# A change to a kernel

A Trainium2 kernel in raw Bass. Each change is traced through the code before it is run; then its result is given, and at the end why.

## The inputs

From the reference program:

~~~python
D_MODEL = 1024
BATCH = 1
SEQ = 256
DEPTH = 1
GLA_HEADS = 4
GLA_DK = 128
GLA_DV = 256
GLA_RANK = 16
GLA_TAU = 16.0
GLA_CHUNK = 64
GLA_QK = GLA_HEADS * GLA_DK
GLA_V = GLA_HEADS * GLA_DV
SGU_GROUPS = 8
SGU_CH = D_MODEL // SGU_GROUPS
SGU_W = SGU_GROUPS * SGU_CH
SGU_CHUNK = 128
PEER_HEADS = 8
PEER_NKEYS = 128
PEER_NEXP = PEER_NKEYS * PEER_NKEYS
PEER_DQ = 256
PEER_TOPK = 16
PEER_BLOCK = 128
EPS = 1e-6
IN_SIZES = (GLA_QK, GLA_QK, GLA_V, GLA_V, GLA_RANK, SGU_W, SGU_W, D_MODEL, D_MODEL)
IN_WIDTH = sum(IN_SIZES)
IN_SPLITS = [int(s) for s in np.cumsum(IN_SIZES)[:-1]]
DEPTH_2 = 2
GRID_W = 64
CTX_LEN = 256
ROPE_THETA = 10000.0
Q_BLOCK = 128
MLA_HEADS = 4
MLA_Q_RANK = 256
MLA_KV_RANK = 128
MLA_NOPE = 64
MLA_ROPE = 32
MLA_V = 64
DIFF_HEADS = 4
DIFF_QK = 32
DIFF_V = 2 * DIFF_QK
GQA_HEADS = 8
GQA_KV_HEADS = 2
GQA_DIM = 64
GQA_GROUP = GQA_HEADS // GQA_KV_HEADS
MIX_WIDTH = MLA_HEADS * MLA_V + DIFF_HEADS * DIFF_V + GQA_HEADS * GQA_DIM
def setup_inputs(seed=0):
    out = dict(first_inputs(seed))
    for name, value in second_inputs(seed + 1).items():
        if name != "x":
            out[name + "_2"] = value
    return out
def setup_inputs(seed=0):
    import zlib
    import numpy as np
    out = dict(_drawn_inputs(seed))
    spreads = {}
    factors = {'b_ada': 4.124,
     'norm1_w': 8.0,
     'w_alpha_up': 2.741,
     'b_alpha': 8.0,
     'gla_norm_w': 8.0,
     'sgu_ln_w': 8.0,
     'sgu_ln_b': 8.0,
     'sgu_b': 8.0,
     'norm2_w': 8.0,
     'peer_w_q': 8.0,
     'peer_keys1': 8.0,
     'peer_keys2': 8.0,
     'peer_down': 8.0,
     'peer_up': 8.0,
     'final_norm_w': 2.899,
     'g_attn_pre_2': 2.919,
     'g_mla_q_2': 8.0,
     'g_mla_kv_2': 6.572,
     'lambda_q2_2': 4.18,
     'lambda_k2_2': 7.059,
     'g_diff_sub_2': 24.616,
     'g_gqa_q_2': 8.0,
     'g_gqa_k_2': 8.0,
     'g_ffn_post_2': 2.893,
     'g_attn_post_2': 4.615,
     'lambda_q1_2': 8.0,
     'lambda_k1_2': 8.0}
    for name, (base, spread) in spreads.items():
        noise = np.random.default_rng([zlib.crc32(name.encode()), seed]).standard_normal(out[name].shape)
        drawn = base * np.exp(spread * noise) if base else spread * noise
        out[name] = __import__('jax').numpy.asarray(drawn.astype(out[name].dtype))
    for name, factor in factors.items():
        out[name] = (out[name] * factor).astype(out[name].dtype)
    return out
~~~

## The kernel

This version passes the check below. Parts that the changes do not touch are left out, as marked.

~~~python
from contextlib import ExitStack
import numpy as np
import concourse.bass as bass
from concourse import mybir
ALU = mybir.AluOpType
ACT = mybir.ActivationFunctionType
AX = mybir.AxisListType
F32 = mybir.dt.float32
F32R = mybir.dt.float32r
U32 = mybir.dt.uint32
P = 128
EPS = 1e-6
D = 1024
# ... lines 14 to 19 left out
NF = 22
# ... lines 21 to 38 left out
class Points:
    def __init__(self):
        self.known, self.bank, self.counting = {}, {}, True
# ... lines 42 to 49 left out
    def up(self, name, by, keys):
        sem = self.sem(name)
        self.count[name] += by
        for k in keys:
            self.known[k] = (name, self.count[name])
        return sem, by
    def at(self, *key):
        return self.known.get(key, ("start", 1)) if self.counting else self.known[key]
class Engine:
    def __init__(self, e, name, points):
        self.e, self.name, self.points = e, name, points
        self.stage, self.own, self.passed = "start", None, {}
    def wait_ge(self, *at):
        for p in at:
            if p is not None and self.passed.get(p[0], 0) < p[1]:
                self.passed[p[0]] = p[1]
                self.e.wait_ge(self.points.sem(p[0]), p[1])
    def up(self, *keys):
        name = self.name + "_" + self.stage
        sem, by = self.points.up(name, 1, keys)
        self.own = (name, self.points.count[name])
        return sem, by
# ... lines 72 to 82 left out
def chunk_keys(step):
# ... lines 84 to 104 left out
    if kind == "fh":
        return [("ffn", a[0], 2 * a[2] + a[3], (0, 1024))]
    if kind == "fy":
        return [("ffd", a[0], a[2], (0, 1024))]
    return []
def ada_steps(m, blocks):
    return [("ada", m, b) for b in blocks]
def qkv_steps(l, s, full):
    t = (l, s, "a")
    out = [("nT", t, i, k) for i in range(2) for k in range(2)]
    out += [("pj", l, s, 7)] + [("pj", l, s, 0)] * full + [("scl", l, s, "k")] + [("scl", l, s, "q")] * full
    out += [("pj", l, s, j) for j in ((4, 5, 6) if full else (6,))]
    out += [("lr1", l, s, "k"), ("lr2", l, s, "k", 0), ("lr2", l, s, "k", 1), ("kpe", l, s), ("gn", l, s)]
    out += [("tr", l, s, "ka", i) for i in range(2)] + [("pj", l, s, 3)]
    if full:
        out += [("lr1", l, s, "q"), ("lr2", l, s, "q", 0), ("lr2", l, s, "q", 1), ("qpe", l, s)]
    out += [("tr", l, s, n, i) for n in (("kk", "pg", "qa") if full else ("kk",)) for i in range(2)]
    out += [("pj", l, s, j) for j in ((1, 2) if full else (2,))]
    return out + [("rd", l, s)] + [("tr", l, s, "pd", i) for i in range(2)]
def qkv_diff_first(l, s):
    t = (l, s, "a")
    first = [("nT", t, i, k) for i in range(2) for k in range(2)] + [("pj", l, s, 1), ("pj", l, s, 2), ("rd", l, s)]
    first += [("pj", l, s, 3)] + [("tr", l, s, "pd", i) for i in range(2)]
    rest = [("pj", l, s, 7), ("pj", l, s, 0), ("scl", l, s, "k"), ("scl", l, s, "q")]
    rest += [("pj", l, s, 4), ("lr1", l, s, "k"), ("pj", l, s, 5), ("lr2", l, s, "k", 0), ("lr2", l, s, "k", 1), ("kpe", l, s)]
    rest += [("lr1", l, s, "q"), ("pj", l, s, 6), ("gn", l, s)]
    rest += [("tr", l, s, "ka", i) for i in range(2)] + [("lr2", l, s, "q", i) for i in range(2)] + [("qpe", l, s)]
    return first, rest + [("tr", l, s, n, i) for n in ("qa", "kk", "pg") for i in range(2)]
# ... lines 133 to 138 left out
def attend_steps(l, s):
    out = []
    for n in range(48):
        out += [("as", l, s, n)] * (n < 40) + [("nm", l, s, n - 2)] * (2 <= n < 42)
        if 4 <= n < 44 and UNITS[n - 4][3]:
            out.append(("at", l, s, n - 4))
        if 6 <= n < 46 and UNITS[n - 6][2:] == (1, 1):
            out.append(("av", l, s, head_of(n - 6)))
        if 8 <= n < 48 and UNITS[n - 8][2:] == (1, 1) and UNITS[n - 8][0] != 1 and UNITS[n - 8][1] % 2:
            out.append(("ao", l, s, head_of(n - 8) // 2 - 2))
        out += [("df_a", l, s)] * (n == 24) + [("df_b", l, s)] * (n == 27) + [("dT", l, s)] * (n == 30)
    return out
def out_steps(l, s):
    return ([("gB", l, s, "a", h) for h in range(2)] + [("op", l, s, j) for j in range(4)] +
            [("an_a", l, s, "a"), ("an_b", l, s, "a")])
def pre_steps(l, s):
    t = (l, s, "f")
    out = [("norm_k", t), ("norm_b", t)] + [("nT", t, i, k) for i in range(2) for k in range(2)]
    return out + [("gB", l, s, "f", h) for h in range(2)]
def ffn_steps(l, s):
    out = []
    for j in range(NF + LAG):
        out += [("fh", l, s, j, 0)] * (j < NF) + [("fz", l, s, j - 1)] * (1 <= j <= NF)
        out += [("fh", l, s, j, 1), ("fs", l, s, j)] * (j < NF) + [("fy", l, s, j - LAG)] * (j >= LAG)
    return out + [("fo", l, s), ("an_a", l, s, "f"), ("an_b", l, s, "f")]
COST = {"nT": 0.5, "pj": 5.8, "lr1": 0.6, "lr2": 1.0, "tr": 0.6, "as": 1.0, "at": 0.5, "av": 1.5,
        "gB": 0.6, "op": 5.8, "fh": 2.9, "fy": 2.8, "pd": 2.9, "pu": 2.8, "scl": 0.5, "gn": 2.0, "rd": 1.0,
        "norm_a": 3.0, "norm_b": 4.0, "norm_k": 3.0, "an_a": 3.0, "an_b": 4.0, "peer_out": 3.0, "ada": 1.5}
def weave(a, b):
    cost = lambda steps: [COST.get(s[0], 0.3) for s in steps]
    ca, cb = cost(a), cost(b)
    ta, tb = sum(ca), sum(cb)
    out, i, j, da, db = [], 0, 0, 0.0, 0.0
    while i < len(a) or j < len(b):
        if j == len(b) or (i < len(a) and da / ta <= db / tb):
            out.append(a[i])
            da += ca[i]
            i += 1
        else:
            out.append(b[j])
            db += cb[j]
            j += 1
    return out
def make_plan():
# ... lines 183 to 189 stand in the diff
    plan += [("qk", j) for j in range(4)] + [("z",)]
    mix = []
    for j in range(4):
        mix += [("v", j), ("decay", j)]
    mix += [("sv", 0), ("decay", 4), ("sv", 1), ("decay", 5), ("sv", 2), ("sv", 3)]
    mix += [("ktT", i) for i in range(2)] + [("su", 0), ("ln", 0)] + [("AT", i) for i in range(2)]
    mix += [("S", 0, 0), ("S", 0, 1), ("su", 1), ("ln", 1), ("S", 1, 0), ("S", 1, 1), ("su", 2), ("ln", 2)]
    mix += [("S", 2, 0), ("S", 2, 1), ("su", 3), ("ln", 3)]
# ... lines 198 to 201 left out
    for step in mix:
        plan.append(step)
        if step[0] in among:
            n = among[step[0]][step[1]]
            plan, fill = plan + fill[:n], fill[n:]
    plan += fill + [("merge", 0), ("merge", 1)] + [("gB1", h) for h in range(2)]
    plan += [("mT", i, h) for i in range(2) for h in range(2)] + [("wout", j) for j in range(4)]
# ... lines 209 to 212 left out
    def soon(k, parts=4):
        got, early[:] = early[:k * parts], early[k * parts:]
        return got
    plan += [("top_in",), ("norm_a", "h2"), ("norm_b", "h2")]
    plan += [("nT", "h2", i, k) for i in range(2) for k in range(2)]
    for h in range(8):
        plan += [("wq", h)] + [("t16", h - 1, 0)] * (h > 0) + soon(1, 2) + [("t16", h - 1, 1)] * (h > 0) + soon(1, 2)
        plan += [("sc", h)]
    plan += soon(1) + [("t16", 7, 0)] + soon(1) + [("t16", 7, 1), ("IF",)]
    for i in range(2):
        plan += [("cand", i)] + soon(2)
        for q in range(4):
            plan += [("top2", i, q)] + soon(3 if q < 3 else 2)
        for q, tiles in enumerate((2, 2, 2, 2, 1, 1)):
            plan += [("pick", i, q)] + soon(tiles)
        plan += [("selT", i)]
    rest, n = len(early), 0
    plan += [("oh", 0), ("oh", 1), ("oh", 2)]
    for t in range(128):
        plan += [("g", t)] + [("oh", t + 3)] * (t + 3 < 128)
        while n < rest and (n + 1) * 128 <= (t + 1) * rest:
            plan += soon(1, 1)
# ... lines 235 to 238 left out
    for k in range(P + LAG):
        kept = k < NA
        peer += tile("pl", k + 2, k + 2 < NA) + tile("pd", k, NA <= k < P)
        peer += tile("pm", k + 1, k + 1 < NA) + tile("ph", k - 1, NA < k <= P)
        peer += tile("pu", k - LAG, k >= LAG)
        peer += tile("ph", k, kept) + tile("pm", k, NA <= k < P)
        peer += [("sil2", 0)] * (k == 2) + [("sil3", 0)] * (k == 6)
        peer += take(k >= 10 and (k % 5 == 0 if k < NA else k > 102 or k % 2 == 0))
    cut = peer.index(("pd", 102))
    ctx = [("c_in",), ("gB2", 0), ("gB2", 1), ("lam",), ("norm_a", (0, 1, "a")), ("norm_b", (0, 1, "a"))]
    ctx += qkv_steps(0, 1, True)
    peer += late + [("mods", 0, "f")]
# ... lines 251 to 260 stand in the diff
    plan += chain[:1] + kv1[4:5] + chain[1:2] + kv1[5:6] + chain[2:3] + kv1[6:7] + chain[3:] + kv1[7:-2] + first[:5]
    plan += kv1[-2:] + first[5:]
    rows = attend_steps(1, 0)
    mla = rows.index(("as", 1, 0, 16))
    plan += weave(others, rows[:mla]) + rows[mla:]
    return plan + out_steps(1, 0) + pre_steps(1, 0) + ffn_steps(1, 0) + [("done",)]
SEQ = [NA - 2, NA - 1] + list(range(NA - 2)) + list(range(NA, P))
PLAN = make_plan()
ORDER, CHUNKS = [], {}
# ... lines 270 to 276 left out
def program(nc, dram, out_d, xs_d, as_d, T):
    with ExitStack() as st:
# ... lines 279 to 281 left out
        def v2(ap, a):
            return ap.rearrange("p (a b) -> p a b", a=a)
# ... lines 284 to 290 left out
        R = sb("R", 28672)
# ... lines 292 to 315 left out
        def ps(*key):
            return bk[T.bank.get(key, 0)][:, :]
        def stat(off, n, s=0):
            return ST[:, 160 * s + off:160 * s + off + n]
# ... lines 320 to 331 left out
        mods = {}
# ... lines 333 to 354 left out
        S = [room(1024) for _ in range(3)]
# ... lines 356 to 381 left out
        LX = [v2(R[:, 0:2048], 2), v2(R[:, 2048:4096], 2)]
# ... lines 383 to 403 left out
        QS = {}
# ... lines 405 to 446 left out
        def turned_after(l, s, n):
            if n == "pd":
                return T.at("pd", l, s) if s == 0 else T.at("out", ("pj", l, s, 2))
            if n == "qa":
                return T.at("qa", l, s) if s == 0 else T.at("out", ("lr2", l, s, "q", 1))
# ... lines 452 to 454 left out
        def score_in(l, s, n):
            kind, h, i, u = UNITS[n]
            q, kv, c = QS[(l, s)], kv_of(l, s), slice(i * P, (i + 1) * P)
            if kind == 0:
                return q["QM3"][0:96, h, c], [v[0][0:96, h] for v in kv]
            if kind == 1:
                d = 2 * h + u
                r = slice(32 * (d % 4), 32 * (d % 4) + 32)
                return q["QD3"][r, d // 4, c], [v[1][r, d // 4] for v in kv]
            r = slice(64 * (h % 2), 64 * (h % 2) + 64)
# ... lines 465 to 468 left out
        def weights_t(l, s, g):
            nk = 2 if s else 4
            return QS[(l, s)]["PT"][g % 2][:, 0:256 * nk].rearrange("p (k t) -> p k t", k=nk)
        def block_of(p):
            return p if p < 2 else p + 2
        NORM = {
            "h1": dict(x3=X3, xn=big, ht=ht, A=AB[:, 0:8], B=MOD[:, 0:8], s=0),
            "h2": dict(x3=X3, xn=xn2, ht=ht2, A=AB[:, 16:24], B=MOD[:, 24:32], s=0),
            "fin": dict(x3=LX[0], xn=yb, ht=None, s=0),
        }
        for l, s in ((0, 0), (0, 1), (1, 0), (1, 1)):
            m, q = mods[(l, s)], QS[(l, s)]
            NORM[(l, s, "a")] = dict(x3=LX[s], xn=q["xn"], ht=q["hT"], A=m["A"], B=m["B"], s=s)
            if (l, s) != (1, 1):
                NORM[(l, s, "f")] = dict(x3=LX[s], xn=q["oY"], ht=q["junk"], A=m["FA"], B=m["FB"], s=s)
        def ss_of(t):
            s = NORM[t]["s"]
            known = ("norm_k", t) in CHUNKS
            return stat(6 if known else 0, 2, s), stat(2, 2, s), stat(4, 2, s)
# ... lines 488 to 497 left out
        def hid_act(key):
# ... lines 499 to 503 left out
            return QS[key[:2]]["junk"][:, (n % 3) * 256:(n % 3) * 256 + 256]
        block = st.enter_context(nc.Block())
        @block.sync
        def sync_program(e):
            sp = Engine(e, "sp", T)
            for n, key in enumerate(ORDER):
                if n >= NRAW:
                    if IS_SPLIT[n - NRAW]:
                        sp.wait_ge(T.at("hi", n - NRAW), T.at("lo", n - NRAW))
# ... lines 513 to 521 stand in the diff
            def load(name, out, in_):
                e.dma_start(out, in_).then_inc(*T.up("d_" + name, 16, [(name,)]))
            def power(out, a, n, *key):
                pool.wait_ge(T.at("rs_a", *key))
                e.tensor_tensor(out, a, con["half"][:, 0:n], ALU.pow).then_inc(*pool.up(("rs_p",) + key))
            def mask(ap, pattern, start, cm, *keys):
                e.affine_select(out=ap, in_=ap, compare_op=ALU.is_ge, fill=0.0, base=start, pattern=pattern,
                                channel_multiplier=cm).then_inc(*pool.up(*keys))
            def sil():
# ... lines 531 to 534 left out
            def sil2(l):
# ... lines 536 to 538 left out
                else:
                    pool.wait_ge(T.at("out", ("dT", 0, 0)))
                load(f"crow2_{l}", crow2, dram["rows"][5760:7808].partition_broadcast(P))
# ... lines 542 to 544 left out
            def mix_in():
                pool.wait_ge(T.at("A1"))
                for name, d, at in (("gws", gws, 0), ("lnw", lnw, 1024), ("lnb", lnb, 2048)):
                    load(name, d, dram["rows"][at:at + 1024].partition_broadcast(P))
                load("sgw", sgw, dram["sgw"][:, :])
                e.memset(msk, 1.0).then_inc(*pool.up())
                pool.wait_ge(pool.own)
                e.memset(msk.rearrange("p (a b) -> p a b", b=64)[:, :, 0:1], 0.0).then_inc(*pool.up(("msk",)))
# ... lines 553 to 560 left out
            def ln(n):
                if n == 1:
                    power(stat(12, 2), stat(10, 2), 2, "ln")
            def on():
                power(stat(24, 8), stat(16, 8), 8, "on")
            def top_in():
                pool.wait_ge(T.at("x1", 3), T.at("full", ("wout", 3)))
                load("keys", keys, dram["keys"][:, :])
                e.dma_start(xs_d[:, :], X).then_inc(*T.up("d_xs", 16, [("saved",)]))
            def c_in():
                pool.wait_ge(T.at("mul", ("peer", 99)), T.at("saved"))
                load("x3", R[:, 0:2048], xs_d[:, :])
                load("xc", LX[1], dram["ctx"].rearrange("b (i p) d -> p (b i) d", p=P))
                load("srow", srow, dram["rows"][4096:4736].partition_broadcast(P))
                load("fn", fn, dram["rows"][3072:4096].partition_broadcast(P))
            def nT(t, i, k):
                if (i, k) == (1, 1) and t[2:] == ("a",):
                    l, s = t[:2]
                    q = QS[(l, s)]
# ... lines 580 to 583 left out
            def scl(l, s, n):
                off = 56 if n == "k" else 62
                power(stat(off + 2, 2, s), stat(off, 2, s), 2, "scl", l, s, n)
            def gn(l, s):
                n = 2 * (10 - QS[(l, s)]["n0"])
                power(stat(88, n, s), stat(68, n, s), n, "gn", l, s)
            def an_a(l, s, k):
                power(stat(10, 2, s), stat(8, 2, s), 2, "an", l, s, k)
            def df_a(l, s):
                power(stat(144, 8, s), stat(136, 8, s), 8, "diff", l, s)
            steps = {"sil": sil, "sil2": sil2, "norm_a": norm, "norm_k": norm, "mix_in": mix_in, "AT": at_, "ln": ln, "on": on,
                     "top_in": top_in, "c_in": c_in, "nT": nT, "scl": scl, "gn": gn,
                     "an_a": an_a, "df_a": df_a}
# ... lines 597 to 601 left out
        def scalar_program(e):
            act = Engine(e, "act", T)
            def A(out, in_, func, *points, bias=0.0, scale=1.0, accum=None):
                if accum is None:
                    ins = e.activation(out, in_, func, bias=bias, scale=scale)
                else:
                    ins = e.activation(out, in_, func, bias=bias, scale=scale, accum_out=accum)
                ins.then_inc(*act.up(*points))
# ... lines 610 to 616 left out
            def squares(x3, ss, junk, *points):
                for i in range(2):
                    act.wait_ge(act.own)
                    A(junk, x3[:, i, :], ACT.Square, *(points if i else ()), accum=ss[:, i:i + 1])
# ... lines 621 to 626 left out
            def sil_():
                e.dma_start(crow, dram["rows"][4736:5760].partition_broadcast(P)).then_inc(*T.up("d_crow", 16, [("crow_in",)]))
                e.dma_start(cols[:, :], dram["cols"][:, :]).then_inc(*T.up("d_cols", 16, [("cols",)]))
                e.dma_start(cons[:, :], dram["cons"][:, :]).then_inc(*T.up("d_cons", 16, [("cons",)]))
                act.wait_ge(T.at("crow_in"))
                A(crow, crow, ACT.Silu, ("crow",))
            def sil3(l):
                act.wait_ge(T.at(f"crow2_{l}"))
                A(crow2, crow2, ACT.Silu, ("crow2", l))
            def norm_a(t):
                n = NORM[t]
                act.wait_ge({"h1": T.at("x"), "h2": T.at("x1", 3), "fin": T.at("x2", 3), (0, 0, "a"): T.at("fin")}.get(t, T.at("xc")))
                junk = yb if n["ht"] is None else n["ht"][:, 0:1024]
                squares(n["x3"], ss_of(t)[0], junk, ("ss", t))
            def nT(t, i, k):
# ... lines 642 to 644 left out
                if k == 0:
                    key = ("nT", t, i, 0)
                    act.wait_ge(T.at("full", key), {"h1": T.at("A1"), "h2": T.at("A2")}.get(t) or T.at("mods", t[0], t[2]))
# ... lines 648 to 698 left out
            def o_(i, j):
                act.wait_ge(T.at("o", i, j))
                dst = o[:, i * 1024 + j * 512:i * 1024 + (j + 1) * 512]
                for m in range(2):
                    n = i * 4 + 2 * j + m
                    act.wait_ge(act.own)
                    A(xn[:, m * 256:(m + 1) * 256], dst[:, m * 256:(m + 1) * 256], ACT.Square, ("so",),
                      accum=stat(16, 8)[:, n:n + 1])
# ... lines 707 to 729 left out
            def g(n):
# ... lines 731 to 734 left out
                act.wait_ge(T.at("full", key), T.at("saved"))
# ... lines 736 to 749 left out
            def pe_(j, q):
# ... lines 751 to 760 left out
                e.dma_start(as_d[j], a).then_inc(*T.up(f"d_keep{j % 2}", 16, [("kept", j)]))
            def pl(j):
                act.wait_ge(T.at("kept", j), T.at("full", ("g", 63)))
                hidden_free(("peer", j))
                e.dma_start(hid_act(("peer", j)), as_d[j]).then_inc(*T.up(f"d_again{hidden[('peer', j)] % 4}", 16, [("gelu", j)]))
# ... lines 766 to 775 left out
            def lam():
                for l in range(2):
                    act.wait_ge(T.at("lam0", l))
                    A(stat(18 + 4 * l, 2, 1), stat(16 + 4 * l, 2, 1), ACT.Exp, ("lam1", l))
            def pj(l, s, j):
                key, q = ("pj", l, s, j), QS[(l, s)]
                act.wait_ge(T.at("full", key))
                p2 = v2(ps(*key), 2)
                if j == 7:
                    A(q["PM3"][:, :, 256:416], v2(ps(*key)[:, 0:320], 2), ACT.Copy, ("out", key))
                elif j == 0:
                    A(q["PM3"][:, :, 0:256], p2, ACT.Copy, ("out", key))
                elif j in (4, 5):
                    if (l, s) == (1, 0):
                        act.wait_ge(T.at("full", ("tr", l, s, "pd", 1)))
                    A(q["PG3"][:, :, (j - 4) * 256:(j - 3) * 256], p2, ACT.Copy, ("out", key))
                elif j == 6:
                    A(q["PG3"][:, :, 512:640], p2[:, :, 0:128], ACT.Copy)
                    A(q["VV3"][:, :, 512:640], p2[:, :, 128:256], ACT.Copy, ("out", key))
                elif j == 3:
                    A(q["VV3"][:, :, 256:512], p2, ACT.Copy, ("out", key))
                else:
                    if (l, s) != (1, 0):
                        act.wait_ge(T.at("kk", l, s))
                        if q["wqb"] is not None:
                            act.wait_ge(T.at("full", ("tr", l, s, "pg", 1)))
                    A(q["PD3"][:, :, (j - 1) * 256:j * 256], p2, ACT.Copy, ("out", key))
            def scl(l, s, n):
# ... lines 804 to 806 left out
                squares(src3, stat(off, 2, s), QS[(l, s)]["aT"][:, 0:kc * P], ("sq", l, s, n))
            def lr1(l, s, n):
                kc, _, gcol = low(l, s, n)[:3]
                key = ("lr1", l, s, n)
                aT3 = v2(QS[(l, s)]["aT"][:, 0:kc * 256], kc)
                act.wait_ge(T.at("full", key))
                if n == "q":
                    act.wait_ge(T.at("full", ("lr2", l, s, "k", 1)))
                for k in range(kc):
                    A(aT3[:, k, :], ps(*key)[:, k * 256:(k + 1) * 256], ACT.Identity, ("out", key), scale=gcol[:, k:k + 1])
            def lr2(l, s, n, i):
                if n == "q":
                    key = ("lr2", l, s, n, i)
                    act.wait_ge(T.at("full", key), T.at("full", ("tr", l, s, "ka", 1)))
                    A(QS[(l, s)]["KA"][:, i * 384:(i + 1) * 384], ps(*key)[:, 0:384], ACT.Copy, ("out", key))
            def tr_(l, s, n, i):
                key = ("tr", l, s, n, i)
                _, rows, dst = turned(l, s, n, i)
                act.wait_ge(T.at("full", key))
                for d, f, c in dst:
                    A(d, v2(ps(*key)[0:rows, f * P:(f + c) * P], c), ACT.Copy, ("out", key))
            def as_(l, s, n):
                key, q = ("as", l, s, n), QS[(l, s)]
                W = 256 if s else 512
                act.wait_ge(T.at("max", l, s, n))
                if n >= 6:
                    act.wait_ge(T.at("full", ("at", l, s, n - 6)) if UNITS[n - 6][3] else T.at("nm", l, s, n - 5))
                A(q["PR"][n % 6][:, 0:W], ps(*key)[:, 0:W], ACT.Exp, ("out", key), ("p", l, s, n),
                  bias=stat(129 + 2 * (n % 4), 1, s), scale=SCALES[UNITS[n][0]], accum=q["RS"][:, n:n + 1])
            def at(l, s, n):
                key, W = ("at", l, s, n), 256 if s else 512
                g, i = head_of(n), UNITS[n][2]
                act.wait_ge(T.at("full", key))
                if g >= 2:
                    act.wait_ge(T.at("pv", l, s, g - 2))
                A(weights_t(l, s, g)[:, :, i * P:(i + 1) * P], v2(ps(*key)[:, 0:W], W // P), ACT.Copy, ("out", key))
            def ao(l, s, p):
                key = ("av", l, s, p)
                act.wait_ge(T.at("full", key))
                A(H[s][0][:, block_of(p), :], ps(*key)[:, 0:256], ACT.Copy, ("turned",) + key)
            def dT(l, s):
                key = ("dT", l, s)
                act.wait_ge(T.at("full", key))
                A(H[s][0][:, 2:4, :], v2(ps(*key), 2), ACT.Copy, ("turned",) + key)
            def gB(l, s, k, h):
                spread(("gB", l, s, k, h), QS[(l, s)]["gB"][:, h * 512:(h + 1) * 512])
# ... lines 853 to 864 stand in the diff
                    A(v2(QS[(l, s)]["oY"], 2)[:, i, :], LX[s][:, i, :], ACT.Square, ("ssn", l, s, k),
                      accum=stat(6 + i, 1, s))
            def fs(l, s, j):
                key = (l, s, j)
                act.wait_ge(T.at("full", ("fs", l, s, j)))
                hidden_free(key)
                A(hid_act(key), ps("fs", l, s, j)[:, 0:256], ACT.Silu, ("silu",) + key)
# ... lines 872 to 887 stand in the diff
                ahead = max([ahead] + [n + LEAD + 1 for n in CHUNKS[step]])
                while done < min(ahead, len(ORDER)):
                    if IS_SPLIT[done]:
                        split_hi(done)
                    done += 1
                act.stage = STAGE.get(step[0], "layer")
                if step[0] in steps:
                    steps[step[0]](*step[1:])
        @block.vector
        def vector_program(e):
            dve = Engine(e, "dve", T)
            def tt(out, a, b, op, *points):
                e.tensor_tensor(out, a, b, op).then_inc(*dve.up(*points))
            def ts(out, a, s1, s2, op0, op1, *points):
                if op1 is None:
                    e.tensor_scalar(out, a, s1, None, op0).then_inc(*dve.up(*points))
                else:
                    e.tensor_scalar(out, a, s1, s2, op0, op1).then_inc(*dve.up(*points))
            def stt(out, a, s, b, op0, op1, *points):
                e.scalar_tensor_tensor(out=out, in0=a, scalar=s, in1=b, op0=op0, op1=op1).then_inc(*dve.up(*points))
            def cp(out, a, *points):
                e.tensor_copy(out, a).then_inc(*dve.up(*points))
            def rsum(out, a, op, *points):
                e.tensor_reduce(out, a, AX.X, op).then_inc(*dve.up(*points))
# ... lines 912 to 917 left out
            def times_c(n):
# ... lines 919 to 921 left out
                for k, (c, total) in enumerate(sums):
                    last = k == len(sums) - 1
                    if not last:
                        dve.wait_ge(T.at("spare", doubles[-1]) if doubles else None)
                        doubles.append(n)
                    e.tensor_tensor_reduce(out=raw(n) if last else spare[n in in_ext], in0=raw(n), in1=c, scale=1.0, scalar=0.0,
                                           op0=ALU.mult, op1=ALU.add, accum_out=total).then_inc(*dve.up(("times" if last else "spare", n)))
            def mean_eps(ss, width, *key):
                ts(ss, ss, 1.0 / width, EPS, ALU.mult, ALU.add, ("rs_a",) + key)
            def newton(r, y, a, *key):
# ... lines 932 to 934 left out
                stt(y, y, -0.5, a, ALU.mult, ALU.mult)
                dve.wait_ge(dve.own)
                stt(r, y, 1.5, r, ALU.add, ALU.mult)
                dve.wait_ge(dve.own)
            def turn_lo(key, Hs, i, k):
                c = slice(i * P, (i + 1) * P)
# ... lines 941 to 943 left out
            def rope(x4, cs, sn, n, half, tmp, *points):
                c = v2(cs, 2).unsqueeze(2).to_broadcast([P, 2, n, half])
                s = v2(sn, 2).unsqueeze(2).to_broadcast([P, 2, n, half])
# ... lines 947 to 958 left out
                tt(x2, x2, a4, ALU.add, *points)
            def top16(lists):
                first, dropped, second = [], [], []
                for vals, vo, io, work in lists:
                    e.max(vo[:, 0:8], vals).then_inc(*dve.up())
                    first.append(dve.own)
                for (vals, vo, io, work), at in zip(lists, first):
                    dve.wait_ge(at)
                    e.match_replace(work, vo[:, 0:8], vals, NEG).then_inc(*dve.up())
                    dropped.append(dve.own)
                for vals, vo, io, work in lists:
                    e.max_index(io[:, 0:8], vo[:, 0:8], vals).then_inc(*dve.up())
                for (vals, vo, io, work), at in zip(lists, dropped):
                    dve.wait_ge(at)
                    e.max(vo[:, 8:16], work).then_inc(*dve.up())
                    second.append(dve.own)
                for (vals, vo, io, work), at in zip(lists, second):
                    dve.wait_ge(at)
                    e.max_index(io[:, 8:16], vo[:, 8:16], work).then_inc(*dve.up())
# ... lines 978 to 1017 left out
            def nT(t, i, k):
# ... lines 1019 to 1023 left out
                dve.wait_ge(T.at("full", key), {"h1": T.at("A1"), "h2": T.at("A2")}.get(t) or T.at("mods", t[0], t[2]))
                for m in range(4):
                    ts(ht3[:, 4 + m, c], ps(*key)[:, m * P:(m + 1) * P], n["A"][:, 4 + m:5 + m], n["B"][:, 4 + m:5 + m],
                       ALU.mult, ALU.add, ("nT1", t, i), ("out", key))
# ... lines 1028 to 1043 left out
            def decay(n):
# ... lines 1045 to 1050 left out
                elif n == 2:
# ... lines 1052 to 1054 left out
                    for h in range(4):
                        s = slice(h * 256, (h + 1) * 256)
                        e.tensor_tensor_scan(Gc[:, s], msk, la[:, s], 0.0, ALU.mult, ALU.add).then_inc(*dve.up(("G",)))
# ... lines 1058 to 1164 left out
            def pick(i, q):
# ... lines 1166 to 1185 left out
                elif q == 4:
# ... lines 1187 to 1190 left out
                    e.reciprocal(sm, sm).then_inc(*dve.up())
# ... lines 1192 to 1229 left out
            def peer_out():
                for c in range(4):
                    i, h = c // 2, c % 2
                    s, key = slice(h * 512, (h + 1) * 512), ("py", c)
                    dve.wait_ge(T.at("full", ("py",)), T.at("gB2", h), T.at("x3"), dve.own)
# ... lines 1235 to 1247 left out
            def lr2(l, s, n, i):
# ... lines 1249 to 1254 left out
            def kpe(l, s):
# ... lines 1256 to 1261 left out
            def gn(l, s):
# ... lines 1263 to 1265 left out
                ss, r, y = stat(68, 2 * nh, s), stat(88, 2 * nh, s), stat(108, 2 * nh, s)
# ... lines 1267 to 1269 left out
                rsum(v2(ss, 2), sq4, ALU.add)
                dve.wait_ge(dve.own)
                mean_eps(ss, 64, "gn", l, s)
                newton(r, y, ss, "gn", l, s)
                tt(hd, hd, v2(r, 2).unsqueeze(3).to_broadcast([P, 2, nh, 64]), ALU.mult)
                dve.wait_ge(dve.own, T.at("srow"))
                for i in range(2):
                    if nh == 10:
                        tt(hd[:, i, 0:8, :], hd[:, i, 0:8, :],
                           srow[:, 320 * l + 64:320 * l + 128].unsqueeze(1).to_broadcast([P, 8, 64]), ALU.mult)
                    tt(hd[:, i, nh - 2:nh, :], hd[:, i, nh - 2:nh, :],
                       srow[:, 320 * l + 128:320 * l + 192].unsqueeze(1).to_broadcast([P, 2, 64]), ALU.mult, ("gq", l, s))
# ... lines 1282 to 1285 left out
                for i in range(2):
                    cp(KK5[:, i, :, :, :], hd[:, i, nh - 2:nh, :].unsqueeze(2).to_broadcast([P, 2, 2, 64]), ("kk", l, s))
            def qpe(l, s):
                if s == 0:
                    dve.wait_ge(T.at("out", ("lr2", l, s, "q", 1)))
                    rope(QS[(l, s)]["KA4"][:, :, :, 64:96], con["cosS"], con["sinS"], 4, 16, DS[s], ("qa", l, s))
            def rd(l, s):
                if s == 0:
                    dve.wait_ge(T.at("out", ("pj", l, s, 2)))
                    rope(QS[(l, s)]["PD3"].rearrange("p i (n d) -> p i n d", d=32), con["cosS"], con["sinS"], 16, 16,
                         DS[s], ("pd", l, s))
            def as_(l, s, n):
                key, mx = ("as", l, s, n), stat(128 + 2 * (n % 4), 2, s)
# ... lines 1299 to 1301 left out
                rsum(mx[:, 0:1], ps(*key)[:, 0:256 if s else 512], ALU.max)
                dve.wait_ge(dve.own)
                ts(mx[:, 1:2], mx[:, 0:1], -SCALES[UNITS[n][0]], None, ALU.mult, None, ("max", l, s, n))
            def nm(l, s, n):
                q, W, (kind, _, _, u) = QS[(l, s)], 256 if s else 512, UNITS[n]
                r, p = q["RS"][:, n:n + 1], q["PR"][n % 6][:, 0:W]
                dve.wait_ge(T.at("p", l, s, n))
                e.reciprocal(r, r).then_inc(*dve.up())
                if kind == 1 and u == 1:
# ... lines 1311 to 1313 left out
                    stt(p, p, r, q["PR"][(n - 1) % 6][:, 0:W], ALU.mult, ALU.add, ("nm", l, s, n))
                else:
                    dve.wait_ge(dve.own)
                    ts(p, p, r, None, ALU.mult, None, ("nm", l, s, n))
            def ao(l, s, p):
# ... lines 1319 to 1322 left out
            def df_a(l, s):
                key, d, sq, sd = ("avd", l, s), QS[(l, s)]["Yd"], DS[s][:, 0:512], stat(136, 8, s)
                dve.wait_ge(T.at("full", key))
                cp(d, v2(ps(*key), 2), ("out", key))
# ... lines 1327 to 1329 left out
                rsum(sd, sq.rearrange("p (n d) -> p n d", d=64), ALU.add)
                dve.wait_ge(dve.own)
                mean_eps(sd, 64, "diff", l, s)
            def df_b(l, s):
                d = QS[(l, s)]["Yd"].rearrange("p i (h d) -> p (i h) d", d=64)
                sd, r, y = stat(136, 8, s), stat(144, 8, s), stat(152, 8, s)
                newton(r, y, sd, "diff", l, s)
                tt(d, d, r.unsqueeze(2).to_broadcast([P, 8, 64]), ALU.mult)
                dve.wait_ge(dve.own)
                tt(d, d, srow[:, 320 * l:320 * l + 64].unsqueeze(1).to_broadcast([P, 8, 64]), ALU.mult, ("yd", l, s))
            def dT(l, s):
# ... lines 1341 to 1358 stand in the diff
                dve.wait_ge(T.at("silu", *key))
                tt(a, a, ps("fs", *key)[:, 256:512], ALU.mult, ("mul", key), ("out", ("fs",) + key))
# ... lines 1361 to 1376 stand in the diff
                if step[0] != "pe":
                    ahead = max([ahead] + [n + LEAD + 1 for n in CHUNKS[step]])
                elif step[2] == 2:
                    ahead = CHUNKS[("pe", step[1], 0)][0] + LEAD + 1
                while done < min(ahead, len(ORDER)):
                    if IS_SPLIT[done]:
                        split_lo(done)
                    else:
                        times_c(done)
                    done += 1
                dve.stage = STAGE.get(step[0], "layer")
                if step[0] in steps:
                    steps[step[0]](*step[1:])
        @block.tensor
        def tensor_program(e):
            pe = Engine(e, "pe", T)
            held, turn = {}, {}
            def take(key, rotation):
                n = turn.get(rotation, 0)
# ... lines 1396 to 1402 stand in the diff
                ins = e.matmul(out, lhsT, rhs, start=start, stop=stop, skip_group_check=True)
                if points:
                    ins.then_inc(*pe.up(*points))
            def blocks(b, srcs, rows, *points):
                for n, a in enumerate(srcs):
                    ins = e.transpose(b[0:rows, n * P:(n + 1) * P], a, ident)
                    if n == len(srcs) - 1:
                        ins.then_inc(*pe.up(*points))
            def tok(key, b, Hs, n):
                chunks = CHUNKS[key]
                for c, m in enumerate(chunks):
# ... lines 1414 to 1416 left out
                    for i in range(2):
                        for k in range(4):
                            hs = [h[:, 4 * c + k, i * P:(i + 1) * P] for h in Hs]
                            for q, (x, y) in enumerate(pairs(hs, [v[:, k, :] for v in w])):
                                last = i == 1 and k == 3 and q == 2
                                done = [("used", m)] + [("full", key)] * (c == 1)
                                mm(b[:, i * n:(i + 1) * n], x, y, c == 0 and i == 0 and k == 0 and q == 0,
                                   c == 1 and k == 3 and q == 2, *(done if last else ()))
            def feat(m, out, Hs, *points, ks=range(8)):
# ... lines 1426 to 1428 left out
                for k in ks:
                    for q, (x, y) in enumerate(pairs([v[:, k, :] for v in w], [h[:, k, :] for h in Hs])):
                        last = k == 7 and q == 2
                        mm(out, x, y, k == 0 and q == 0, last, *((("used", m),) + points if last else ()))
            def spread(key, gcol, rotation):
                b = take(key, rotation)
                for k in range(4):
                    c = 4 * key[-1] + k
                    mm(b[:, k * P:(k + 1) * P], gcol[:, c:c + 1].to_broadcast([P, P]), ident, True, True,
# ... lines 1438 to 1456 left out
            def alr():
                b = take(("alr",), MIX)
                pe.wait_ge(T.at("walr_lo"), T.at("hT", "h1", 1))
                for k in range(8):
                    for q, (x, y) in enumerate(pairs([w[:, 16 * k:16 * k + 16] for w in walr2], [h[:, k, :] for h in H[0]])):
                        last = k == 7 and q == 2
                        mm(b[0:16, 0:256], x, y, k == 0 and q == 0, last, *((("full", ("alr",)),) if last else ()))
# ... lines 1464 to 1491 left out
            def S_(c, j):
                b = take(("S", c, j), MIX)
                rows = slice(64 * (c % 2), 64 * (c % 2) + 64)
# ... lines 1495 to 1589 left out
            def lr1(l, s, n):
# ... lines 1591 to 1594 left out
                for i in range(2):
                    src = QS[(l, s)]["aT"][:, 512 + i * w:512 + (i + 1) * w] if n == "k" else src3[:, i, :]
                    for k in range(kc):
                        ins = e.transpose(b[:, k * 256 + i * P:k * 256 + (i + 1) * P], src[:, k * P:(k + 1) * P], ident)
                        if i == 1 and k == kc - 1:
                            ins.then_inc(*pe.up(("full", key)))
            def lr2(l, s, n, i):
# ... lines 1602 to 1609 left out
            def tr_(l, s, n, i):
                key = ("tr", l, s, n, i)
                srcs, rows, _ = turned(l, s, n, i)
# ... lines 1613 to 1615 left out
            def as_(l, s, n):
                key, (qa, ks) = ("as", l, s, n), score_in(l, s, n)
                b = take(key, SCORE[(l, s)])
                if n in (0, 16, 24):
                    kt, qt = {0: ("pd", "pd"), 16: ("ka", "qa"), 24: ("kk", "pg")}[n]
                    pe.wait_ge(*[T.at("out", ("tr", l, k, kt, 1)) for k in (0, 1)[s:]], T.at("out", ("tr", l, s, qt, 1)))
                for m, k in enumerate(ks):
                    mm(b[:, m * 256:(m + 1) * 256], qa, k, True, True, *((("full", key),) if m == len(ks) - 1 else ()))
            def at(l, s, n):
                key = ("at", l, s, n)
                b = take(key, SCORE[(l, s)])
                pe.wait_ge(T.at("nm", l, s, n))
                blocks(b, [QS[(l, s)]["PR"][n % 6][:, k * P:(k + 1) * P] for k in range(2 if s else 4)], P, ("full", key))
            def av(l, s, g):
                vals, pt, last = value_in(l, s, g), weights_t(l, s, g), 1 if s else 3
# ... lines 1631 to 1651 left out
            def dT(l, s):
# ... lines 1653 to 1656 left out
            def gB(l, s, k, h):
                pe.wait_ge(T.at("mods", l, "f"))
                spread(("gB", l, s, k, h), mods[(l, s)]["ga" if k == "a" else "gf"], REST[(l, s)])
            def op(l, s, j):
                b = take(("op", l, s, j), REST[(l, s)])
                pe.wait_ge(T.at("out", ("dT", l, s)), T.at("out", ("av", l, s, 5)))
                tok(("op", l, s, j), b, H[s], 256)
# ... lines 1664 to 1669 left out
            def fy(l, s, j):
# ... lines 1671 to 1673 left out
                second_product((l, s, j), CHUNKS[("fy", l, s, j)][0], [ps("fy", l, s, c) for c in range(4)], j == 0,
                               j == NF - 1, *((("full", ("fy", l, s)),) if j == NF - 1 else ()))
# ... lines 1676 to 1700 left out
def kernel(**inputs):
# ... lines 1702 to 1716 left out
    rows = np.concatenate(
# ... lines 1718 to 1728 left out
    ffn = np.concatenate([a["w_ffn_gate_2"].reshape(2, D, NF, 1, P), a["w_ffn_up_2"].reshape(2, D, NF, 1, P)],
# ... lines 1730 to 1752 left out
        "ffn": np.stack([tiles(ffn[l], P) for l in range(2)]),
# ... lines 1754 to 1771 left out
~~~

## The check

Each version is built for the chip and then run in the instruction-level simulator with its race detector on. The run must end, and the outputs must be finite and agree with the reference within bounds. A version can fail by a data race, a semaphore race, a deadlock, NaN or inf, wrong values, a read of memory that it has not written, or a refusal by the build. The simulator fills memory that was never written with NaN and refuses most reads of bytes that still belong to an earlier tile.

## Change 1, to the kernel above

~~~diff
--- before.py
+++ after.py
@@ -183,7 +183,7 @@
     first, l0, l1 = ("ada",), ("ada2", 0), ("ada2", 1)
     fill = ada_steps(first, range(16, 48)) + [("A2",)]
     late = ada_steps(l0, range(16)) + [("mods", 0, "a")] + ada_steps(l0, range(16, 48))
-    last = [("sil2", 1), ("sil3", 1)] + ada_steps(l1, range(48))
+    last = ada_steps(l1, range(48))
     plan = [("sil",)] + ada_steps(first, range(6)) + [("norm_a", "h1")] + ada_steps(first, range(6, 12))
     plan += [("norm_b", "h1")] + ada_steps(first, range(12, 16)) + [("A1",), ("mix_in",)]
     plan += [("nT", "h1", i, k) for i in range(2) for k in range(2)] + [("alr",)]
@@ -251,10 +251,10 @@
     plan += peer[:cut] + weave(peer[cut:], ctx)
     chain = [("peer_out",), ("norm_a", "fin"), ("norm_b", "fin"), ("norm_a", (0, 0, "a")), ("norm_b", (0, 0, "a"))]
     plan += weave(chain + qkv_steps(0, 0, True), attend_steps(0, 1)) + attend_steps(0, 0)
-    side = weave(out_steps(0, 1) + pre_steps(0, 1) + ffn_steps(0, 1), last[:26])
+    side = [("sil2", 1)] + out_steps(0, 1) + [("sil3", 1)] + pre_steps(0, 1) + weave(ffn_steps(0, 1), last[:24])
     plan += weave(out_steps(0, 0) + pre_steps(0, 0), side) + [("mods", 1, "a")]
     kv1 = qkv_steps(1, 1, False)
-    ffn = weave(ffn_steps(0, 0)[:-3], last[26:]) + [("mods", 1, "f")]
+    ffn = weave(ffn_steps(0, 0)[:-3], last[24:]) + [("mods", 1, "f")]
     plan += ffn[:60] + weave(ffn[60:], [("norm_k", (1, 1, "a")), ("norm_b", (1, 1, "a"))] + kv1[:4])
     chain = [("fo", 0, 0), ("an_a", 0, 0, "f"), ("an_b", 0, 0, "f"), ("norm_k", (1, 0, "a")), ("norm_b", (1, 0, "a"))]
     first, others = qkv_diff_first(1, 0)
@@ -513,9 +513,11 @@
                     else:
                         sp.wait_ge(T.at("times", n - NRAW))
                 e.dma_start(raw(n), source(key)).then_inc(*T.up(f"raw{n % NRAW}", 16, [("raw", n)]))
-            sp.wait_ge(T.at("x3", 1, 0, "f"))
-            e.dma_start(out_d.rearrange("b (i p) d -> p (b i) d", p=P), LX[0]).then_inc(*T.up("d_out", 16, [("stored",)]))
-            sp.wait_ge(T.at("stored"), T.at("saved"))
+            out3 = out_d.rearrange("b (i p) d -> p (b i) d", p=P)
+            for i in range(2):
+                sp.wait_ge(T.at("x3" if i else "x3a", 1, 0, "f"))
+                e.dma_start(out3[:, i, :], LX[0][:, i, :]).then_inc(*T.up(f"d_out{i}", 16, [("stored", i)]))
+            sp.wait_ge(T.at("stored", 0), T.at("stored", 1), T.at("saved"))
         @block.gpsimd
         def gpsimd_program(e):
             pool = Engine(e, "pool", T)
@@ -853,12 +855,11 @@
             def op(l, s, j):
                 key = ("op", l, s, j)
                 act.wait_ge(T.at("full", key))
-                A(v2(QS[(l, s)]["oY"], 2)[:, :, j * 256:(j + 1) * 256], v2(ps(*key), 2), ACT.Copy, ("out", key))
-            def an_a(l, s, k):
-                q = QS[(l, s)]
-                if k == "f":
-                    act.wait_ge(T.at("out", ("fy", l, s, 2)))
-                squares(v2(q["oY"], 2), stat(8, 2, s), q["junk"][:, 0:1024], ("an_s", l, s, k))
+                for i in range(2):
+                    if i:
+                        act.wait_ge(T.at("scaled", key))
+                    A(QS[(l, s)]["junk"][:, i * 256:(i + 1) * 256], ps(*key)[:, i * 256:(i + 1) * 256], ACT.Square,
+                      *([("out", key), ("an_s", l, s, "a")] if i else []), accum=stat(40 + 4 * i + j, 1, s))
             def an_b(l, s, k):
                 for i in range(2):
                     act.wait_ge(T.at("x3" if i else "x3a", l, s, k))
@@ -872,16 +873,19 @@
             def fz(l, s, j):
                 hidden_hi((l, s, j))
             def fo(l, s):
-                for i in range(2):
-                    key = ("fy", l, s, 2 * i + 1)
+                for c in range(4):
+                    key = ("fy", l, s, c)
                     act.wait_ge(T.at("full", ("fy", l, s)))
-                    A(v2(QS[(l, s)]["oY"], 2)[:, i, 512:1024], ps(*key), ACT.Copy, ("out", key))
+                    if c:
+                        act.wait_ge(T.at("scaled", ("fy", l, s, c - 1)))
+                    A(QS[(l, s)]["junk"][:, 512 * (c % 2):512 * (c % 2) + 512], ps(*key), ACT.Square,
+                      ("squared", key), ("an_s", l, s, "f"), accum=stat(40 + 4 * (c // 2) + c % 2, 1, s))
             steps = {"sil": sil_, "sil3": sil3, "norm_a": norm_a, "nT": nT, "mix_in": mix_in, "qk": qk, "decay": decay,
                      "v": project("v", vt, ACT.Copy), "sv": project("sv", sv, ACT.Gelu), "su": project("su", su, ACT.Gelu),
                      "r": gate_("r", ACT.Silu), "ga": gate_("ga", ACT.Sigmoid), "gb": gate_("gb", ACT.Sigmoid),
                      "ktT": ktT_, "AT": at_, "ln": ln, "o": o_, "gB1": gB1_, "mT": mT, "wq": wq, "sc": sc, "pick": pick,
                      "selT": selT, "g": g, "pe": pe_, "pl": pl, "ph": ph, "fz": fz, "pd": pd, "gB2": gB2_, "lam": lam, "pj": pj, "scl": scl, "lr1": lr1,
-                     "lr2": lr2, "tr": tr_, "as": as_, "at": at, "ao": ao, "dT": dT, "gB": gB, "op": op, "an_a": an_a,
+                     "lr2": lr2, "tr": tr_, "as": as_, "at": at, "ao": ao, "dT": dT, "gB": gB, "op": op,
                      "an_b": an_b, "fs": fs, "fo": fo}
             ahead = done = 0
             for step in PLAN:
@@ -1341,18 +1345,23 @@
                 key = ("dT", l, s)
                 dve.wait_ge(T.at("turned", *key))
                 tt(H[s][1][:, 2:4, :], v2(ps(*key), 2), H[s][0][:, 2:4, :].bitcast(F32), ALU.subtract, ("out", key))
+            def op(l, s, j):
+                key, c = ("op", l, s, j), slice(j * 256, (j + 1) * 256)
+                dve.wait_ge(T.at("full", key), T.at("gB", l, s, "a", 1))
+                tt(v2(QS[(l, s)]["oY"], 2)[:, :, c], v2(ps(*key), 2),
+                   QS[(l, s)]["gB"][:, c].unsqueeze(1).to_broadcast([P, 2, 256]), ALU.mult, ("scaled", key))
             def an_a(l, s, k):
+                parts = v2(stat(40, 8, s), 2)[:, :, 0:4 if k == "a" else 2]
                 dve.wait_ge(T.at("an_s", l, s, k))
+                rsum(stat(8, 2, s), parts, ALU.add)
+                dve.wait_ge(dve.own)
                 mean_eps(stat(8, 2, s), D, "an", l, s, k)
             def an_b(l, s, k):
                 q, a, r, y = QS[(l, s)], stat(8, 2, s), stat(10, 2, s), stat(12, 2, s)
                 newton(r, y, a, "an", l, s, k)
-                dve.wait_ge(T.at("gB", l, s, k, 1))
                 for i in range(2):
-                    yi = v2(q["oY"], 2)[:, i, :]
-                    stt(yi, yi, r[:, i:i + 1], q["gB"], ALU.mult, ALU.mult)
-                    dve.wait_ge(dve.own)
-                    tt(LX[s][:, i, :], LX[s][:, i, :], yi, ALU.add, ("x3" if i else "x3a", l, s, k))
+                    stt(LX[s][:, i, :], v2(q["oY"], 2)[:, i, :], r[:, i:i + 1], LX[s][:, i, :], ALU.mult, ALU.add,
+                        ("x3" if i else "x3a", l, s, k))
             def fs(l, s, j):
                 key = (l, s, j)
                 a = hid_act(key)
@@ -1361,16 +1370,16 @@
             def fz(l, s, j):
                 hidden_lo((l, s, j))
             def fo(l, s):
-                for i in range(2):
-                    key = ("fy", l, s, 2 * i)
-                    dve.wait_ge(T.at("full", ("fy", l, s)))
-                    cp(v2(QS[(l, s)]["oY"], 2)[:, i, 0:512], ps(*key), ("out", key))
+                for c in range(4):
+                    key, h = ("fy", l, s, c), slice(512 * (c % 2), 512 * (c % 2) + 512)
+                    dve.wait_ge(T.at("full", ("fy", l, s)), T.at("gB", l, s, "f", 1))
+                    tt(v2(QS[(l, s)]["oY"], 2)[:, c // 2, h], ps(*key), QS[(l, s)]["gB"][:, h], ALU.mult, ("scaled", key))
             steps = {"A1": a1, "A2": a2, "mods": mods_, "norm_a": norm_a, "norm_k": norm_k,
                      "norm_b": norm_b, "nT": nT, "mix_in": mix_in, "alr": alr, "z": z_, "decay": decay, "S": S_, "ln": ln, "o": o_,
                      "on": on, "sgu": sgu, "r": gate_("r", o), "ga": gate_("ga", o), "gb": gate_("gb", su),
                      "merge": merge, "mT": mT, "wout": wout, "t16": t16, "IF": if_, "cand": cand, "top2": top2,
                      "pick": pick, "oh": oh_, "pm": pm, "ph": ph, "fz": fz, "lam": lam, "peer_out": peer_out, "scl": scl, "lr2": lr2,
-                     "kpe": kpe, "gn": gn, "qpe": qpe, "rd": rd, "as": as_, "nm": nm, "ao": ao, "df_a": df_a, "df_b": df_b, "dT": dT,
+                     "kpe": kpe, "gn": gn, "qpe": qpe, "rd": rd, "as": as_, "nm": nm, "ao": ao, "df_a": df_a, "df_b": df_b, "dT": dT, "op": op,
                      "an_a": an_a, "an_b": an_b, "fs": fs, "fo": fo}
             ahead = done = 0
             for step in PLAN:
@@ -1396,7 +1405,8 @@
                 turn[rotation] = n + 1
                 b = rotation[n % len(rotation)]
                 if b in held:
-                    pe.wait_ge(T.at("out", held[b]))
+                    pe.wait_ge(*([T.at("squared", held[b]), T.at("scaled", held[b])] if held[b][0] == "fy" else
+                                 [T.at("out", held[b])]))
                 held[b], T.bank[key] = key, b
                 return bk[b][:, :]
             def mm(out, lhsT, rhs, start, stop, *points):
~~~

### Trace

1. Hunks in order.
   - `make_plan`: `last` loses `sil2`/`sil3`. These now stand before `out_steps(0, 1)` and before `pre_steps(0, 1)`. The cuts move from 26 to 24. Buffer crow2.
   - sync: two stores, `d_out0` and `d_out1`, after `x3a` and `x3`.
   - ACT `op`: two Squares from PSUM into `junk[:, 0:512]`, accumulating in stat 40 to 47. ACT `an_a` is gone.
   - ACT `fo`: four Squares into junk halves, with points `squared` and `an_s`.
   - ACT table drops `an_a`.
   - DVE `op`: new product of PSUM by gB into oY, point `scaled`.
   - DVE `an_a`: a sum of the parts. DVE `an_b`: one stt per half.
   - DVE `fo`: four products. DVE table gains `op`.
   - PE `take`: waits on `squared` and `scaled` for fy banks.

2. Plan hunk. Do the 48 ada blocks for l1 stay whole? `last[:24]` and `last[24:]` give 24 + 24 = 48. The order sil2, four `op` steps, sil3, then ada steps keeps producer before consumer. Pool's printed `else` branch waits `T.at("out", ("dT", 0, 0))`, and dT(0,0) belongs to `attend_steps(0, 0)`, placed before `side`. No cycle appears. The l = 0 ada steps are in `late`, long before. The part of `sil2` between its branches is left out, so its whole wait list is not visible.

3. Store hunk. `x3a` for i=0 is posted by the DVE stt of half 0, and `x3` by half 1. Each DMA reads only its half. The two DMAs use separate semaphores, each raised by 16, so partial counts cannot mix. The final wait covers both and `saved`. ACT `an_b` only reads LX. Sound.

4. ACT and DVE `op`, j=0. Both consumers start from `T.at("full", key)`. ACT issues Square i=0 from `ps(*key)[:, 0:256]` to `junk[:, 0:256]`, column 40. DVE, once gB h=1 is out, reads all 512 columns of that same bank into oY. Does anything order the first Square against the DVE read? ACT's `if i: act.wait_ge(T.at("scaled", key))` applies only to i=1. DVE waits `full` and `gB` only. The i=0 Square carries no point that DVE could await. Nothing orders the two.

5. Does read against read matter? The Trainium skill's PSUM page says that two engines on one bank × quadrant at once raise PSUM_COLLISION, with ScalarE-read against VectorE-read included, and that wrong data results. Both accesses cover partitions 0 to 127. Three other printed shared PSUM reads are ordered: DVE `dT` waits `turned`, DVE `fs` waits `silu`, and ACT `as_` waits `max`. Here the chain is missing. This is an unordered bank conflict that exists for j=0, 1, 2, 3.

6. Is the bank freed correctly? `take` awaits `out` of an op key. That point is posted by Square i=1, which itself waited for `scaled`. It comes from ACT's own counter, whose value includes Square i=0 as well. PE cannot overwrite early. This explains the wait at i=1, but does not help step 4.

7. Junk in `op` over trips. j=0 writes 0:256 and 256:512. j=1 writes 0:256 again. Between them ACT awaits `scaled` (DVE) and `full` of j=1 (PE). Neither DVE `op` nor the printed PE `op` waits for the ACT Square of the preceding j. `take` may wait an earlier occupant of the bank, but the length of `REST` is left out. The old `squares` had `act.wait_ge(act.own)` before each write of its junk, and `o_` has it too. The removed block took that wait along. The same bytes are therefore written twice by ACT with no completion wait visible, a possible write-after-write race.

8. ACT `fo`. c=0 writes junk 0:512, c=1 writes 512:1024, c=2 writes 0:512 again. Before c=2 ACT waits `("scaled", ("fy", l, s, 1))`, a DVE point. DVE `fo` waits only for `full` and `gB`, so that point says nothing about Square c=0. `full` of fy was met at c=0 already. No `act.own` stands there. With every line printed, the write of c=2 over the bytes of c=0 has no semaphore path from the first write. The same holds for c=3 over c=1. The ScalarE queue is FIFO in issue, and the skill's DVE page treats same-engine dependences as needing more than queue order for reads after writes. It does not say that overlapping ACT writes are safe.

9. PSUM in `fo`. Square c=0 and the DVE product c=0 both start at `full` and read one bank. After product 0, DVE goes straight on to bank 1 while ACT is released for bank 1 by `scaled` of 0. ACT's wait on c-1 thus aligns both engines on bank c instead of separating them. DVE never waits `squared`. The conflict repeats for c=1, 2, 3.

10. Freeing of fy banks. `take` awaits both `squared` and `scaled` for a held fy key. The keys `("fy", l, s, c)` agree with both producers. No missing name.

11. Statistic columns. `op` writes 40+4i+j, which is 40 to 43 and 44 to 47. `fo` writes 40, 41, 44, 45. `v2(stat(40, 8, s), 2)[:, :, 0:4 or 0:2]` picks exactly those. All are written before the last `an_s`, whose count on ACT's own counter covers the earlier Squares. Is the sum over unscaled values? The Squares read PSUM, not oY, as the old norm did. The value is r·(y·g) + x, the old product regrouped. Right. Whether another buffer uses columns 40 to 47 is on lines left out.

12. Removed `dve.wait_ge(T.at("gB", l, s, k, 1))` in `an_b`: the wait moved into `op` and `fo`, where gB is now read. The gB "f" refill on ACT comes after nT, which follows x3 and therefore the DVE reads. oY in `op` is complete before the stt: `newton` waits `dve.own` first. The in-place stt on LX is elementwise and takes SBUF operands. Each new DVE product has one PSUM input and fp32 SBUF output, which is legal.

13. Junk against hidden tiles: `hid_act` uses junk 0:768. Square c=0 comes after `full` of fy, posted after the last second product at j == NF - 1. The hi/lo splits feed that product, so their reads are over. Closed.

14. Weighing. Values, names, plan order and PSUM reuse hold. The faults are the unordered ACT and DVE reads of one bank, first met at `op` of (0,1), then the junk rewrites in `op` and in `fo`. Both kinds are accesses that nothing orders. The forecast is a data race report, with the remaining doubt being whether the checker counts read against read and same-engine rewrites.

Verdict before the run: it fails with a data race (chance of passing: 36 in 100).

### Result

The version failed with a data race.

~~~text
PsumBankConflict: PSUM bank conflict (core 0): DVE READ(bk0) and the earlier Activation READ(bk0) both use PSUM bank 0, partitions 0-31, and nothing orders them: the earlier instruction is Activation instruction #1288 and engine DVE is only synchronized with Activation instructions through #1287.
Prior Instruction I-5035 : ACT Activation wait:S[pe_layer]>=249 out=[dt.float32@R_set+11140:[[28672, 128], [1, 256]], dt.float32@ST_set+200:[[320, 128], [1, 1]]] in=[dt.float32@bk0_set:[[512, 128], [1, 256]], 0, 1, 0] func=ActivationFunctionType.Square  update:S[act_layer]++1
Current Instruction I-10185 : DVE TensorTensor wait:S[act_layer]>=225 out=[dt.float32@R_set+9092:[[28672, 128], [1024, 2], [1, 256]]] in=[dt.float32@bk0_set:[[512, 128], [1, 512]], dt.float32@R_set+8068:[[28672, 128], [0, 2], [1, 256]]] op=AluOpType.mult  update:S[dve_layer]++1
~~~

## Trying a fix

Steps 4 and 5 found it, and step 9 its twin in `fo`. Activation #1288 is the i=0 Square of `op` (0,1,0), column 160+40. DVE is only synchronized through #1287, and its `act_layer` wait of 225 does not reach #1288. Every Square needs its own bank's `scaled`; `act.own` orders junk rewrites.

~~~diff
--- before.py
+++ after.py
@@ -857,6 +857,5 @@
                 act.wait_ge(T.at("full", key))
                 for i in range(2):
-                    if i:
-                        act.wait_ge(T.at("scaled", key))
+                    act.wait_ge(T.at("scaled", key), act.own)
                     A(QS[(l, s)]["junk"][:, i * 256:(i + 1) * 256], ps(*key)[:, i * 256:(i + 1) * 256], ACT.Square,
                       *([("out", key), ("an_s", l, s, "a")] if i else []), accum=stat(40 + 4 * i + j, 1, s))
@@ -877,6 +876,5 @@
                     key = ("fy", l, s, c)
                     act.wait_ge(T.at("full", ("fy", l, s)))
-                    if c:
-                        act.wait_ge(T.at("scaled", ("fy", l, s, c - 1)))
+                    act.wait_ge(T.at("scaled", key), act.own)
                     A(QS[(l, s)]["junk"][:, 512 * (c % 2):512 * (c % 2) + 512], ps(*key), ACT.Square,
                       ("squared", key), ("an_s", l, s, "f"), accum=stat(40 + 4 * (c // 2) + c % 2, 1, s))
~~~

Each Square now follows the DVE product on its own bank, and `act.own` orders the junk rewrites. DVE `op` and `fo` wait for no Square, so the new waits add no direct cycle. A hidden risk remains: DVE's lookahead by `LEAD` at `op` (0,1,3) could reach an l1 ada chunk two places on, likely needing `sil3`, which ACT issues later. That would deadlock. Left-out uses of columns 40 to 47 are a smaller doubt. Chance of passing: 66 in 100.

The patched version deadlocked.

~~~text
DeadlockException: Deadlock detected!
simulate(): machine quiescent with 11 timeline(s) still parked — deadlock:
  Core 0: DVE waits for ACT, ACT waits for DVE.
  Core 0: DVE is stuck at I-10247 (EventSemaphore, just before kernel.py:929): act_mod (Sem149) is 2 and must be >= 3. ACT I-5088 (Activation, kernel.py:608) would add 1, but comes 6 instructions after I-5079, where ACT is stuck.
  Core 0: ACT is stuck at I-5079 (EventSemaphore, just before kernel.py:610): dve_layer (Sem106) is 466 and must be >= 467. DVE I-10251 (TensorTensor, kernel.py:902) would add 1, but comes 5 instructions after I-10247, where DVE is stuck; 458 more instructions would add to it.
[cut]
~~~

### A second try, on top of the first

The bank conflict is gone and a deadlock it hid now shows. ACT stands at I-5079, a Square's wait, likely in `op` (0,1,3), for `dve_layer` 467, posted by the product I-10251. DVE stands at I-10247, likely in `times_c`, for `act_mod` 3, posted by I-5088, the `sil3` activation behind ACT's Squares. DVE runs its `LEAD` lookahead before a step's product; after `op` (0,1,3) come one fh chunk and then the first l1 ada chunk, which likely needs crow2. Change 1 set this off by putting `("sil3", 1)` after `out_steps(0, 1)` while `op` makes ACT wait for DVE. Moving the Squares ahead of the products would not help, since `sil3` would still follow `an_b`, which waits for DVE's `x3`. So `sil3` must precede these steps, straight after `sil2`. The message is cut.

~~~diff
--- before.py
+++ after.py
@@ -252,5 +252,5 @@
     chain = [("peer_out",), ("norm_a", "fin"), ("norm_b", "fin"), ("norm_a", (0, 0, "a")), ("norm_b", (0, 0, "a"))]
     plan += weave(chain + qkv_steps(0, 0, True), attend_steps(0, 1)) + attend_steps(0, 0)
-    side = [("sil2", 1)] + out_steps(0, 1) + [("sil3", 1)] + pre_steps(0, 1) + weave(ffn_steps(0, 1), last[:24])
+    side = [("sil2", 1), ("sil3", 1)] + out_steps(0, 1) + pre_steps(0, 1) + weave(ffn_steps(0, 1), last[:24])
     plan += weave(out_steps(0, 0) + pre_steps(0, 0), side) + [("mods", 1, "a")]
     kv1 = qkv_steps(1, 1, False)
~~~

ACT now issues `sil3` before any `op` of this part of the plan. It waits only for the crow2 load, which Pool starts after `dT` (0,0), a step DVE passes earlier, so the cycle opens. The load's place and the ada chunks stay as they were, and no memory is added. Remaining doubts are the later, unexecuted parts: the new `fo` order, other lookahead cycles through left-out waits, and final values. Chance of passing: 73 in 100.

The patched version passed the check.

The run confirms that the version now ends with right values; no run on a chip was made. The two patches together cure both faults. `act.own`, untested alone, also orders Squares on disjoint junk halves; the conflict in `fo` was never reported. Given up: `sil3`'s place after `out_steps(0, 1)`. "Every Square needs" is too strong: the reverse order would serve. "`sil3` must precede these steps" too: later l1 ada steps would also break the cycle. The lookahead's reach, `times_c`'s wait and the stuck step rest on left-out lines.

## Why change 1 failed

Two engines that read one PSUM bank × quadrant need an order, in either direction, on every trip. The rule comes from the message and from the Trainium skill's PSUM page, which has measured error status 1004 and wrong read data for ScalarE-read against VectorE-read, so a run on a chip would go wrong when the two reads overlap. This kernel was not run on a chip.

Before the change, ACT's `op` was the only printed reader of its bank, and in `fo` each fy bank had one reader: DVE took c = 0 and 2, ACT c = 1 and 3.

The second fault has its own rule: an engine that works on coming chunks before a step may wait there for a later step of another engine, so that step must not stand behind a wait for a point that the first engine posts only after that work. Before, the weave put `sil3` after `op` (0,1,0), ahead of `an_b`, and ACT's `op` waited only for the matmul, so `sil3` could be reached while DVE was held in its lookahead.

The trace in hindsight. The forecast of a data race was right. Step 4 decided it, and step 5 supplied the rule. The result settles step 14's doubt whether read against read counts, and bears out its "first met at `op` of (0,1)", stated without working the weave.

Step 2's "No cycle appears" is false, and with it step 14's claim that plan order holds: the deadlock came once the conflict was gone. Step 2 compared the order of steps but not DVE's printed lookahead by `LEAD`, which runs before a step's product. Since the value of `LEAD` is left out, the cycle could be suspected there, not proved.

The conflict in `fo` (step 9) and the junk rewrites of steps 7 and 8 were never reported by a run. Step 7 rests partly on the left-out `REST`. The patched version covers all three with its waits for `scaled` and `act.own`.

To carry over. When a change lets two engines use one PSUM bank × quadrant, check that on every trip a wait, direct or through a third engine, puts one access after the other has completed, the first trip of a loop with `if i:` or `if c:` included; reads alone already collide. Where such a wait is new, or a step moves behind one, check also what the awaited engine's lookahead may wait for before it posts the point.
